# A change to a kernel

A Trainium2 kernel in Tile. Each change is traced through the code before it is run; then its result is given, and at the end why.

## The inputs

From the reference program:

~~~python
D_MODEL = 1024
BATCH = 1
SEQ = 512
DEPTH = 2
N_A_LAYERS = DEPTH // 2
N_B_LAYERS = DEPTH - N_A_LAYERS
HEAD_DIM = 64
MIX_WIDTH = D_MODEL
MEM_HEADS = 4
MEM_WIDTH = MEM_HEADS * HEAD_DIM
MAIN_WIDTH = MIX_WIDTH - MEM_WIDTH
CHUNK = 128
A_GROUPS = 6
A_GROUP_DIM = MAIN_WIDTH // A_GROUPS
FOX_HEADS = MAIN_WIDTH // HEAD_DIM
Q_BLOCK = 128
N_MEM = 256
D_FF = -(-8 * D_MODEL // (3 * 256)) * 256
RMS_EPS = 1e-6
LN_EPS = 1e-5
FORGET_BIAS = 4.0
DEPTH_2 = 1
CHUNK_2 = 64
EPS = 1e-6
SWA_HEADS = 16
SWA_KV_HEADS = 2
SWA_HEAD_DIM = 64
SWA_GROUP = SWA_HEADS // SWA_KV_HEADS
SWA_WINDOW = 128
SWA_WIN_CHUNKS = SWA_WINDOW // CHUNK_2
SWA_BLOCK = 128
GLA_HEADS = 4
GLA_KEY_DIM = D_MODEL // 2
GLA_VAL_DIM = D_MODEL
GLA_DK = GLA_KEY_DIM // GLA_HEADS
GLA_DV = GLA_VAL_DIM // GLA_HEADS
GLA_GATE_RANK = 16
GLA_GATE_NORM = 16.0
MEM_HEAD_DIM = 64
MEM_WIDTH_2 = MEM_HEADS * MEM_HEAD_DIM
D_FF_2 = -(-(8 * D_MODEL) // (3 * 256)) * 256
IN_COLS = int(sum(IN_SIZES))
def setup_inputs(seed=0):
    out = dict(first_inputs(seed))
    for name, value in second_inputs(seed + 1).items():
        if name != "x":
            out[name + "_2"] = value
    return out
def setup_inputs(seed=0):
    import zlib
    import numpy as np
    out = dict(_drawn_inputs(seed))
    spreads = {}
    factors = {'ln_mem': 4.836,
     'ln_v_b': 5.597,
     'b_forget': 26.472,
     'norm_mix_w_2': 8.0,
     'b_gate_2': 8.0,
     'attn_sinks_2': 8.0,
     'gla_gate_b_2': 6.169,
     'gla_norm_w_2': 8.0,
     'norm_mem_q_w_2': 8.0,
     'norm_mem_kv_w_2': 8.0,
     'norm_ffn_w_2': 7.768,
     'norm_final_w_2': 8.067}
    for name, (base, spread) in spreads.items():
        noise = np.random.default_rng([zlib.crc32(name.encode()), seed]).standard_normal(out[name].shape)
        drawn = base * np.exp(spread * noise) if base else spread * noise
        out[name] = jnp.asarray(drawn.astype(out[name].dtype))
    for name, factor in factors.items():
        out[name] = (out[name] * factor).astype(out[name].dtype)
    return out
~~~

## The kernel

This version passes the check below. Parts that the changes do not touch are left out, as marked.

~~~python
from contextlib import ExitStack
import numpy as np
import concourse.bass as bass
import concourse.tile as tile
from concourse import mybir
from concourse._compat import with_exitstack
from concourse.masks import make_identity
F32 = mybir.dt.float32
F32R = mybir.dt.float32r
BF16 = mybir.dt.bfloat16
AF = mybir.ActivationFunctionType
ALU = mybir.AluOpType
AX = mybir.AxisListType
PSUM = bass.MemoryType.PSUM
D = 1024
S = 512
NMEM = 256
MAIN = 768
FF = 2816
KT = 8
FT = FF // 128
FH = FT // 2
RMS_EPS = 1e-6
LN_EPS = 1e-5
BIG = 2.0 ** 100
HALVES = ((0, 256), (256, 512))
LNEXP, EXPTANH = "natural_log_exp_and_others", "exp_and_others"
SILU, GELU = "silu_and_others", "gelu_apprx_tanh_and_others"
GAINS = ["mix_pre0", "mix_pre1", "mix_post0", "mix_post1", "ffn_pre0", "ffn_pre1", "ffn_post0",
         "ffn_post1", "mem0", "mem1", "shared", "mix2", "memq2", "memkv2", "ffn2", "final2"]
GC = {n: 8 * i for i, n in enumerate(GAINS)}
C_BGATE = 8 * len(GAINS)
C_BGLA = C_BGATE + 16
C_GNORM = C_BGLA + 4
NCOL = C_GNORM + 2
class Job:
    def __init__(self, key, ap, kw, nk, lo):
        self.key, self.ap, self.kw, self.nk, self.lo = key, ap, kw, nk, lo
        self.grouped = None
        self.raw = None
        self.parts = None
def drain(g):
    for _ in g:
        pass
def chain(*gs):
    for g in gs:
        yield from g
# ... lines 48 to 50 left out
        for _ in range(na):
# ... lines 52 to 56 left out
        for _ in range(nb):
# ... lines 58 to 63 left out
class Net:
    RAW = 4
    def __init__(self, ctx, tc, A):
        self.tc, self.nc, self.A = tc, tc.nc, A
        self.const = ctx.enter_context(tc.tile_pool(name="const", bufs=1))
        self.rawp = ctx.enter_context(tc.tile_pool(name="raw", bufs=self.RAW))
        self.tiny = ctx.enter_context(tc.tile_pool(name="tiny", bufs=3))
        self.big = ctx.enter_context(tc.tile_pool(name="big", bufs=88))
        self.psp = ctx.enter_context(tc.tile_pool(name="psum", bufs=8, space=PSUM))
        self.n = 0
        self.jobs = []
        self.ahead = 2
        self.act_set = None
        self.di = self.si = self.ui = 0
    def name(self, s):
        self.n += 1
        return f"{s}_{self.n}"
    def T(self, s="t", dt=F32):
        return self.big.tile([128, 512], dt, tag="t", name=self.name(s))
    def R(self, s="r"):
        return self.T(s, F32R)
    def P(self, s="p"):
        return self.psp.tile([128, 512], F32, tag="p", name=self.name(s))
    def Y(self, w, s="y", tag=None):
        return self.tiny.tile([128, w], F32, tag=tag or f"y{w}", name=self.name(s))
    def mm(self, out, lhsT, rhs, start, stop):
        self.nc.tensor.matmul(out=out, lhsT=lhsT, rhs=rhs, start=start, stop=stop)
    def mm3(self, out, wh, wl, ah, al, start, stop):
        self.mm(out, wh, ah, start, False)
        self.mm(out, wh, al, False, False)
        self.mm(out, wl, ah, False, stop)
    def tr(self, out, in_):
        self.nc.tensor.transpose(out, in_, self.ident)
    def act(self, out, in_, func=AF.Copy, **kw):
        self.nc.scalar.activation(out=out, in_=in_, func=func, **kw)
    def tt(self, out, in0, in1, op, eng=None):
        (eng or self.nc.vector).tensor_tensor(out=out, in0=in0, in1=in1, op=op)
    def add(self, out, a, b, eng=None):
        self.tt(out, a, b, ALU.add, eng)
    def mul(self, out, a, b, eng=None):
        self.tt(out, a, b, ALU.mult, eng)
    def sub(self, out, a, b, eng=None):
        self.tt(out, a, b, ALU.subtract, eng)
    def stt(self, out, in0, scalar, in1, op0, op1):
        self.nc.vector.scalar_tensor_tensor(out=out, in0=in0, scalar=scalar, in1=in1, op0=op0, op1=op1)
    def ts(self, out, in0, s1, s2=None, op0=ALU.mult, op1=None):
        if s2 is None:
            self.nc.vector.tensor_scalar(out=out, in0=in0, scalar1=s1, scalar2=None, op0=op0)
        else:
            self.nc.vector.tensor_scalar(out=out, in0=in0, scalar1=s1, scalar2=s2, op0=op0, op1=op1)
    def copy_r(self, out, in_):
        self.nc.sync.dma_start(out=out.bitcast(F32), in_=in_.bitcast(F32))
    def table(self, *names):
        if self.act_set not in names:
            self.act_set = names[0]
            self.nc.scalar.preload_act_table_set(names[0])
    def split(self, hi, lo, src, eng=None):
        self.act(hi, src)
        self.sub(lo, src, hi.bitcast(F32), eng)
    def split_new(self, src, s="s", eng=None):
        hi, lo = self.R(s + "h"), self.R(s + "l")
        self.split(hi, lo, src, eng)
        return hi, lo
    def g(self, name, k):
        c = GC[name] + k
        return self.gains[:, c:c + 1]
    def job(self, key, ap, kw, nk, lo="v"):
        self.jobs.append(Job(key, ap, kw, nk, lo))
    def _dma(self):
        j = self.jobs[self.di]
        self.di += 1
        n = j.kw * j.nk
        j.raw = self.rawp.tile([128, 1024], F32, tag="raw", name=self.name("raw"))
        self.nc.sync.dma_start(out=j.raw[:, :n], in_=j.ap)
    def _split(self):
# ... lines 139 to 142 left out
        eng = self.nc.gpsimd if j.lo == "g" else None
# ... lines 144 to 151 left out
        j.raw = None
    def prefetch(self, splits):
        while self.si < min(len(self.jobs), splits):
            while self.di < min(len(self.jobs), self.si + self.RAW):
                self._dma()
            self._split()
        while self.di < min(len(self.jobs), self.si + self.RAW):
            self._dma()
    def use(self, key):
        j = self.jobs[self.ui]
        assert j.key == key, (j.key, key)
        self.ui += 1
        n = min(self.ui + self.ahead, len(self.jobs))
        while n < len(self.jobs) and self.jobs[n - 1].grouped and self.jobs[n].grouped == self.jobs[n - 1].grouped:
            n += 1
        self.prefetch(n)
        parts, j.parts = j.parts, None
        return parts
    def proj(self, outs, a, evac, toks=((0, S),), step=2, order=None):
        ws = []
        for keys in outs:
            w = []
            for key in keys:
                w += self.use(key)
            ws.append(w)
        order = order or list(range(len(a)))
        cnt = 0
        for t0, t1 in toks:
            pss = [self.P("pj") for _ in ws]
            for k in order:
                ah, al = a[k]
                for i, w in enumerate(ws):
                    self.mm3(pss[i][:, t0:t1], w[k][0], w[k][1], ah[:, t0:t1], al[:, t0:t1],
                             k == order[0], k == order[-1])
                    cnt += 1
                    if cnt % step == 0:
                        yield
            for i in range(len(ws)):
                evac(i, pss[i], t0, t1)
            yield "end"
    def rchain(self, acc_list, t0, t1, r):
        self.rchain_end(self.rchain_start(acc_list, t0, t1, r))
    def rchain_start(self, acc_list, t0, t1, r):
        return self.rchain_act(self.rchain_sum(acc_list, t0, t1), r)
    def rchain_sum(self, acc_list, t0, t1):
        ps = self.P("ss")
        c = slice(t0, t1)
        n = len(acc_list)
        for i, a in enumerate(acc_list):
            self.mm(ps[:, c], self.ones, a, i == 0, i == n - 1)
        return ps, c
    def rchain_act(self, state, r):
        ps, c = state
        v, l = self.T("v"), self.T("l")
        self.table(LNEXP)
        self.act(l[:, c], ps[:, c], AF.Ln, scale=1.0 / D, bias=self.eps6)
        self.act(l[:, c], l[:, c], AF.Exp, scale=-0.5)
        self.act(v[:, c], ps[:, c], AF.Identity, scale=1.0 / D, bias=self.eps6)
        return v, l, r, c
    def rchain_end(self, state):
        v, l, r, c = state
        t = self.T("t")
        self.stt(t[:, c], l[:, c], -0.5, l[:, c], ALU.mult, ALU.mult)
        self.mul(t[:, c], t[:, c], v[:, c])
        self.stt(r[:, c], t[:, c], 1.5, l[:, c], ALU.add, ALU.mult)
    def rtok(self, r, out, n=4):
        ps = self.P("rt")
        for i in range(n):
            self.tr(ps[:, i * 128:(i + 1) * 128], r[:, i * 128:(i + 1) * 128])
        self.nc.vector.tensor_copy(out=out.rearrange("p (n o) -> p n o", o=1),
                                   in_=ps.rearrange("p (n c) -> p n c", c=128)[:, :n, 0:1])
    def small_rsqrt(self, out, v, w):
        l, t = self.Y(w), self.Y(w)
        self.table(LNEXP)
        self.act(l, v, AF.Ln)
        self.act(l, l, AF.Exp, scale=-0.5)
        self.stt(t, l, -0.5, l, ALU.mult, ALU.mult)
        self.mul(t, t, v)
        self.stt(out, t, 1.5, l, ALU.add, ALU.mult)
    def pre_split(self, k, gname, hl, c):
        hi, lo = hl
        self.act(hi[:, c], self.h[k][:, c], scale=self.g(gname, k))
        self.stt(lo[:, c], self.h[k][:, c], self.g(gname, k), hi[:, c].bitcast(F32), ALU.mult, ALU.subtract)
    def sq_acc(self, acc, src, c, first, eng=None):
        if first:
            self.act(acc[:, c], src, AF.Square)
        else:
            t = self.T("sq")
            self.act(t[:, c], src, AF.Square)
            self.add(acc[:, c], acc[:, c], t[:, c], eng or self.nc.gpsimd)
    def new_a(self, n=KT):
        return [(self.R("ah"), self.R("al")) for _ in range(n)]
    def setup(self):
        nc, c = self.nc, self.const
        self.gains = c.tile([128, NCOL], F32, name="gains")
        nc.sync.dma_start(out=self.gains, in_=self.A["cols"])
        self.ident = c.tile([128, 128], F32, name="ident")
        make_identity(nc, self.ident)
        self.ones = c.tile([128, 128], F32, name="ones")
        nc.vector.memset(self.ones, 1.0)
        self.eps6 = c.tile([128, 1], F32, name="eps6")
        nc.vector.memset(self.eps6, RMS_EPS)
        self.identb = c.tile([128, 128], BF16, name="identb")
        nc.vector.tensor_copy(out=self.identb, in_=self.ident)
        self.maskb = c.tile([128, 128], BF16, name="maskb")
        m = self.T("mask")
        nc.vector.memset(m[:, :128], 0.0)
        nc.gpsimd.affine_select(out=m[:, :128], in_=m[:, :128], pattern=[[-1, 128]], compare_op=ALU.is_ge,
                                fill=-BIG, base=0, channel_multiplier=1)
        nc.vector.tensor_copy(out=self.maskb, in_=m[:, :128])
        self.halfb = c.tile([128, 18], F32, name="halfb")
    def late_setup(self):
        self.ts(self.halfb[:, :16], self.gains[:, C_BGATE:C_BGATE + 16], 0.5)
        self.ts(self.halfb[:, 16:18], self.gains[:, C_GNORM:C_GNORM + 2], 0.5)
    def build_jobs(self):
        A = self.A
        def stat(key, name, n0, n1, nk=KT, lo="v", base=None):
            base = n0 if base is None else base
            for n in range(n0, n1):
                self.job((key, n - base, 0), A[name][n][:, :nk * 128], 128, nk, lo)
        def mov(key, name, w, per, lo="v"):
            for k0 in range(0, KT, per):
                self.job((key, k0), A[name][:, k0 * w:(k0 + per) * w], w, per, lo)
        def ffn(key, g, u, d):
            for half in range(2):
                for i in range(half * FH, half * FH + FH):
                    stat((key, "g", i), g, i, i + 1)
                    if i == 1:
                        group(3)
                    stat((key, "u", i), u, i, i + 1)
                    if i == 1:
                        group(4)
                for n in range(KT):
                    k0 = half * FH
                    for ci, m in enumerate((8, 3)):
                        self.job((key, "d", half, n, ci), A[d][n][:, k0 * 128:(k0 + m) * 128], 128, m)
                        k0 += m
                if half == 1:
                    group(4)
        def group(n):
            for j in self.jobs[-n:]:
                j.grouped = len(self.jobs)
        stat("mk0", "w_mk0", 0, 2)
        mov("mv0", "w_mv0", 256, 4)
        stat("qm0", "w_in_a", 12, 14)
        mov("va", "w_va", 384, 2)
# ... lines 298 to 327 left out
        stat("qa0", "w_in2", 0, 4)
        stat("qa1", "w_in2", 4, 8)
        for n in range(8):
            stat(("gb", n), "w_in2", 42 + n, 43 + n, lo="g")
            stat(("go", n), "w_go", n, n + 1, lo="g")
        for n in range(8):
            stat(("ga", n), "w_in2", 34 + n, 35 + n)
            stat(("ao", n), "w_ao", n, n + 1)
        stat("mo", "w_mo", 0, 3)
        group(3)
        stat("mo", "w_mo", 3, 8, base=0)
        stat("mq2", "w_mq2", 0, 2)
        stat("mk2", "w_mk2", 0, 2)
        mov("mv2", "w_mv2", 256, 4)
        stat("mmo", "w_mmo", 0, 8, nk=2)
        group(8)
        ffn("f2", "w_g2", "w_u2", "w_d2")
    def mem_load(self, name):
        ts = []
        for i in range(4):
            t = self.T("mem")
            self.nc.sync.dma_start(out=t, in_=self.A[name][:, i * 512:(i + 1) * 512])
            ts.append(t)
        return ts
    def mem_norm(self, mem):
        acc = self.T("macc")
        for i in range(4):
            self.sq_acc(acc, mem[i], slice(0, 512), i == 0, self.nc.vector)
        r = self.T("rmem")
        rt = self.const.tile([128, 2], F32, name=self.name("rmt"))
        done = []
        def get(tok):
            if not done:
                self.rchain([acc[:, 0:256], acc[:, 256:512]], 0, 256, r)
                done.append(0)
            if tok and len(done) == 1:
                self.rtok(r, rt, 2)
                done.append(1)
            return rt if tok else r
        return get
    def mem_split(self, mem, gname):
        a = []
        for i in range(4):
            hi, lo = self.R("mh"), self.R("ml")
            for e in range(2):
                c = slice(e * 256, (e + 1) * 256)
                g = self.g(gname, 2 * i + e)
                self.act(hi[:, c], mem[i][:, c], scale=g)
                self.stt(lo[:, c], mem[i][:, c], g, hi[:, c].bitcast(F32), ALU.mult, ALU.subtract)
                a.append((hi[:, c], lo[:, c]))
        return a
    def mem_k(self, key, a, r, out):
        def evac(i, ps, t0, t1):
            x = self.T("mkx")
            self.mul(x[:, :256], ps[:, :256], r(False)[:, :256])
            kh, kl = self.R("KH"), self.R("KL")
            for e in range(2):
                c = slice(e * 256, e * 256 + 256)
                self.k_stack(kh[:, c], kl[:, c], x[:, :256], e)
                out.append((kh[:, c], kl[:, c]))
        yield from self.proj([[(key, i, 0)] for i in range(2)], a, evac, toks=((0, 256),))
    def k_stack(self, kh, kl, x, e):
        s = slice(e * 64, e * 64 + 64)
        o = slice(64 - e * 64, 128 - e * 64)
        self.act(kh[s], x[s])
        self.copy_r(kh[o], kh[s])
        self.sub(kl[s], x[s], kh[s].bitcast(F32))
        self.copy_r(kl[o], kl[s])
    def q_stack(self, q, x, e):
        s = slice(e * 64, e * 64 + 64)
        o = slice(64 - e * 64, 128 - e * 64)
        self.act(q[s], x[s])
        self.sub(q[o], x[s], q[s].bitcast(F32))
    def mem_v(self, key, a, r, out):
        pss = [self.P("mv") for _ in range(2)]
        for k0 in (0, 4):
            w = self.use((key, k0))
            for i in range(4):
                k = k0 + i
                for tt in range(2):
                    c = slice(tt * 128, tt * 128 + 128)
                    ah, al = a[k]
                    wh, wl = w[i]
                    self.mm3(pss[tt][:, :256], ah[:, c], al[:, c], wh, wl, k == 0, k == 7)
                if i % 2:
                    yield
        for tt in range(2):
            v = self.R("mvc")
            self.v_stack(v.rearrange("p (h c) -> p h c", c=128), pss[tt][:, :256], r(True)[:, tt:tt + 1])
            out.append(v)
        yield
    def v_stack(self, out, ps, r):
        p = ps.rearrange("p (h c) -> p h c", c=64)
        self.act(out[:, :, 0:64], p, scale=r)
        self.stt(out[:, :, 64:128], p, r, out[:, :, 0:64].bitcast(F32), ALU.mult, ALU.subtract)
    def pv_evac(self, ps, dst, e):
        t = self.T("pvt")
        self.act(t[0:64], ps[64:128])
        self.add(dst[e * 64:e * 64 + 64], ps[0:64], t[0:64])
    def mem_attn(self, q, K, V, dst):
        st = {}
        def stage_a(h):
            self.table(LNEXP, EXPTANH)
            kh, kl = K[h]
            nm, sm = self.Y(4, tag="nm"), self.Y(4, tag="sm")
            pt = []
            for b in range(2):
                ps = self.P("mq")
                for i in range(2):
                    c = slice((2 * b + i) * 128, (2 * b + i + 1) * 128)
                    o = ps[:, i * 256:(i + 1) * 256]
                    self.mm(o, q[h][:, c], kh, True, False)
                    self.mm(o, q[h][:, c], kl, False, True)
                self.nc.vector.tensor_reduce(out=nm[:, 2 * b:2 * b + 2], in_=ps.rearrange("p (i k) -> p i k", k=256),
                                             axis=AX.X, op=ALU.max, negate=True)
                p = self.T("mp")
                for i in range(2):
# ... lines 445 to 449 left out
        def stage_n(h):
            pt, sm = st[h]
            rc = self.Y(4, tag="rc")
            self.nc.vector.reciprocal(out=rc, in_=sm)
            for j in range(4):
                p = pt[j // 2][:, (j % 2) * 256:(j % 2) * 256 + 256]
                self.ts(p, p, rc[:, j:j + 1])
        def stage_b(h):
            pt, _ = st[h]
            r = []
            for s in range(2):
                ps = self.P("mt")
                for j in range(4):
                    self.tr(ps[:, j * 128:(j + 1) * 128],
                            pt[j // 2][:, (j % 2) * 256 + s * 128:(j % 2) * 256 + s * 128 + 128])
                r.append(self.split_new(ps, "pT"))
            st[h] = r
        def stage_c(h):
            r = st.pop(h)
            ps = self.P("mo")
            for s in range(2):
                v = V[s][:, h * 128:(h + 1) * 128]
                self.mm(ps, v, r[s][0], s == 0, False)
                self.mm(ps, v, r[s][1], False, s == 1)
            self.pv_evac(ps, dst[h // 2], h % 2)
# ... lines 475 to 478 left out
            if 0 <= n - 1 < 4:
                stage_b(n - 1)
                yield
            if n < 4:
                stage_n(n)
            if 0 <= n - 2 < 4:
                stage_c(n - 2)
                yield
    def mproj(self, key, w, per, a, evac):
        pss = [self.P("mp") for _ in range(4)]
        for k0 in range(0, KT, per):
            ws = self.use((key, k0))
            for i in range(per):
                k = k0 + i
                ah, al = a[k]
                wh, wl = ws[i]
                for tt in range(4):
                    c = slice(tt * 128, tt * 128 + 128)
                    self.mm3(pss[tt][:, :w], ah[:, c], al[:, c], wh, wl, k == 0, k == KT - 1)
                    if tt % 2:
                        yield
        for tt in range(4):
            evac(tt, pss[tt])
        yield
    def out_post(self, groups, a, part, gpost, gnext, order=None, lead=4):
        y = [None] * KT
        acc = self.T("yacc")
        last_sq = {}
        r = self.T("rpost")
        def evac(j, ps, t0, t1):
            c = slice(t0, t1)
            if y[j] is None:
                y[j] = self.T("y")
            if part is None:
                self.act(y[j][:, c], ps[:, c])
                src = ps[:, c]
            else:
                self.add(y[j][:, c], ps[:, c], part[j][:, c])
                src = y[j][:, c]
            if j == KT - 1:
                last_sq[t0] = self.T("sqy")
                self.act(last_sq[t0][:, c], src, AF.Square)
            else:
                self.sq_acc(acc, src, c, j == 0, self.nc.vector if j == KT - 2 else None)
        j0 = 0
        for grp in groups[:-1]:
            yield from self.proj(grp, a, lambda i, ps, t0, t1, j0=j0: evac(j0 + i, ps, t0, t1), order=order)
            j0 += len(grp)
        late = []
        def evac_last(i, ps, t0, t1):
            if t0 == 0:
                evac(j0 + i, ps, t0, t1)
            else:
                late.append((j0 + i, ps, t0, t1))
        gen = self.proj(groups[-1], a, evac_last, toks=HALVES, order=order)
        for v in gen:
            yield
            if v == "end":
                break
        for _ in range(lead):
            next(gen)
            yield
        c = HALVES[0]
        self.rchain([x[:, c[0]:c[1]] for x in (acc, last_sq[0])], *c, r)
        yield from gen
        self.a = self.new_a()
        self.acc = self.T("hacc")
        self._post = (y, acc, last_sq, r, gpost, gnext)
        self.post_half(0, 0, 4)
        for args in late:
            evac(*args)
    def post_half(self, half, k0, k1):
        y, acc, last_sq, r, gpost, gnext = self._post
        c = slice(*HALVES[half])
        for k in range(k0, k1 + 1):
            if k < k1:
                t = self.T("pt")
                self.stt(t[:, c], y[k][:, c], self.g(gpost, k), r[:, c], ALU.mult, ALU.mult)
                self.add(self.h[k][:, c], self.h[k][:, c], t[:, c], self.nc.gpsimd if k in (1, 4, 6) else None)
            if k > k0:
                self.pre_split(k - 1, gnext, self.a[k - 1], c)
                self.sq_acc(self.acc, self.h[k - 1][:, c], c, k == 1)
    def with_post(self, gen, n=4):
        ahead, self.ahead = self.ahead, 0 if n < 12 else self.ahead
        for i, v in enumerate(gen):
            if i == n:
                y, acc, last_sq, r, gpost, gnext = self._post
                c = HALVES[1]
                st = self.rchain_sum([x[:, c[0]:c[1]] for x in (acc, last_sq[c[0]])], *c)
                self.post_half(0, 4, 6)
                st = self.rchain_act(st, r)
                self.post_half(0, 6, KT)
                self.rchain_end(st)
                self.post_half(1, 0, KT)
                self._post = None
                self.ahead = ahead
                self.prefetch(self.ui + ahead)
            yield v
    def lazy_r(self, acc):
        r = self.T("rpre")
        done = []
        def get(t0, t1):
            if not any(d0 <= t0 and t1 <= d1 for d0, d1 in done) and sum(d1 - d0 for d0, d1 in done) < S:
                done.append((t0, t1))
                self.rchain([acc[:, t0:t1]], t0, t1, r)
            return r
        return get
    def ffn_body(self, key, a, rget, first, halves, part_add=None):
        part = [None] * KT
        for half in range(2):
            hid = [None] * FH
            gate, up = {}, {}
            def ev(kind, i, ps, t0, t1):
                r = rget(t0, t1)
                c = slice(t0, t1)
                if kind == "g":
                    if i not in gate:
                        gate[i] = self.T("gate")
                    x = gate[i]
                    self.mul(x[:, c], ps[:, c], r[:, c])
                    if t1 == S:
                        self.table(SILU)
                        self.act(x, x, AF.Silu)
                else:
                    if i not in up:
                        up[i] = self.T("up")
                    u = up[i]
                    self.mul(u[:, c], ps[:, c], r[:, c])
                    if t1 == S:
                        self.mul(u, u, gate.pop(i), self.nc.gpsimd)
                        hid[i - half * FH] = self.split_new(up.pop(i), "h")
            todo = [(kind, i) for i in range(half * FH, half * FH + FH) for kind in "gu"]
            grps = []
            if half == 0:
                grps.append(todo[:first])
                todo = todo[first:]
            grps += [[x] for x in todo]
            for gi, grp in enumerate(grps):
                toks = HALVES if half == 0 and gi == 0 and halves else ((0, S),)
                yield from self.proj([[((key, k, i), 0, 0)] for k, i in grp], a,
                                     lambda q, ps, t0, t1, grp=grp: ev(*grp[q], ps, t0, t1), toks=toks)
            if half == 1:
                self.table(LNEXP)
                self.hid, self.part = hid, part
                return
            def evd(n, ps):
                part[n] = self.T("part")
                if part_add is None:
                    self.act(part[n], ps)
                else:
                    self.add(part[n], ps, part_add[n])
            for n in range(KT):
                yield from self.proj([self.down_keys(key, 0, n)], hid, lambda i, ps, t0, t1, n=n: evd(n, ps))
    def down_keys(self, key, half, n):
        return [(key, "d", half, n, c) for c in range(2)]
    def out_groups(self, key):
        return [[[(key, n, 0)] for n in g] for g in ([0, 1, 2], [3], [4], [5], [6, 7])]
    def down_groups(self, key):
        return [[self.down_keys(key, 1, n) for n in g] for g in ([0], [1], [2], [3], [4], [5], [6, 7])]
    def in_order(self, gen):
        with self.tc.manual_schedule(engines={mybir.EngineType.PE}):
            drain(gen)
    def ffn(self, key, gpost, gnext, pre=()):
        body = self.ffn_body(key, self.a, self.lazy_r(self.acc), 3, True)
        drain(self.with_post(chain(pre, body), 12 if pre else 4))
        self.a = None
        hid, part = self.hid, self.part
        self.hid = self.part = None
        drain(self.out_post(self.down_groups(key), hid, part, gpost, gnext))
    def layer0(self):
        nc, A = self.nc, self.A
        mem = self.mem_load("memT")
        self.prefetch(0)
        self.h = []
        for k in range(KT):
            t = self.T("h")
            nc.sync.dma_start(out=t, in_=A["xT"][k])
            self.h.append(t)
        am = self.mem_split(mem, "mem0")
        K0, V0 = [], []
        rm = []
        gen = self.mem_k("mk0", am, lambda tok: rm[0](tok), K0)
        next(gen)
        rm = [self.mem_norm(mem)]
        next(gen)
        a = self.new_a()
        acc = self.T("hacc")
        for k in range(KT):
            self.pre_split(k, "mix_pre0", a[k], slice(0, S))
            self.sq_acc(acc, self.h[k], slice(0, S), k == 0)
            if k % 2:
                next(gen)
        drain(gen)
        rm = rm[0]
        rget = self.lazy_r(acc)
        drain(self.mem_v("mv0", am, rm, V0))
        Q = []
        def evac_q(i, ps, t0, t1):
            x = self.T("qx")
            self.stt(x, ps, 0.125, rget(0, S), ALU.mult, ALU.mult)
            for e in range(2):
                q = self.R("qs")
                self.q_stack(q, x, e)
                Q.append(q)
        gen = self.proj([[("qm0", i, 0)] for i in range(2)], a, evac_q)
        next(gen)
        lnw, bsp, wsp = {}, [], []
        for i in range(2):
            for nm in ("ln_v_g", "ln_v_b"):
                t = self.T("lnv")
                nc.sync.dma_start(out=t[:, :384], in_=A[nm][:, i * 384:(i + 1) * 384].partition_broadcast(128))
                lnw[nm, i] = t[:, :384]
            t = self.T("bsp")
            nc.sync.dma_start(out=t[:, :384], in_=A["b_sp"][:, i * 384:(i + 1) * 384].partition_broadcast(128))
            bsp.append(t)
            t = self.T("wsp")
            nc.sync.dma_start(out=t[:, :384], in_=A["w_sp"][:, i * 384:(i + 1) * 384])
            t3 = t[:, :384].rearrange("p (g t) -> p g t", t=128)
            nc.gpsimd.affine_select(out=t3, in_=t3, pattern=[[0, 3], [1, 128]], compare_op=ALU.is_ge, fill=0.0,
                                    base=0, channel_multiplier=-1)
            wsp.append(t)
        drain(gen)
        r = rget(0, S)
        rt = self.const.tile([128, 4], F32, name="rt0")
        vg = [[self.T("vg") for _ in range(2)] for _ in range(4)]
        def evac_v(i):
            def f(tt, ps):
                if i == 0 and tt == 0:
                    self.rtok(r, rt)
                self.table(GELU)
                self.act(vg[tt][i][:, :384], ps[:, :384], AF.Gelu_apprx_tanh, scale=rt[:, tt:tt + 1])
            return f
        mixm = [self.T("mixm") for _ in range(2)]
        vgen = chain(self.mproj("va", 384, 2, a, evac_v(0)), self.mproj("vb", 384, 2, a, evac_v(1)))
        for _ in range(5):
            next(vgen)
        drain(weave(vgen, self.mem_attn(Q, K0, V0, mixm), 2, 1))
        ws = []
        for i in range(2):
# ... lines 718 to 720 left out
        mv = self.const.tile([128, 4, 2], F32, name="mv")
        rs = self.const.tile([128, 4], F32, name="lnrs")
        vn = [[None] * 2 for _ in range(4)]
        def ln_stats():
            for tt in range(4):
                s = self.tiny.tile([128, 2, 6], F32, tag="bst", name=self.name("bst"))
                for i in range(2):
                    nc.vector.bn_stats(out=s[:, i, :], in_=vg[tt][i][:, :384])
                nc.vector.bn_aggr(out=mv[:, tt, :], in_=s)
            vv = self.Y(4, tag="lnvv")
            self.ts(vv.rearrange("p (t o) -> p t o", o=1), mv[:, :, 1:2], LN_EPS, op0=ALU.add)
            self.small_rsqrt(rs, vv, 4)
        def ln_apply(tt):
            for i in range(2):
                v = vg[tt][i][:, :384]
                self.ts(v, v, mv[:, tt, 0:1], rs[:, tt:tt + 1], ALU.subtract, ALU.mult)
                self.mul(v, v, lnw["ln_v_g", i])
                self.add(v, v, lnw["ln_v_b", i], nc.gpsimd)
            for i in range(2):
                hi, lo = self.R("vnh"), self.R("vnl")
                self.split(hi[:, :384], lo[:, :384], vg[tt][i][:, :384])
                vn[tt][i] = (hi, lo)
        mix = [None] * KT
        u = [None] * 6
        def evac_u(n, ps):
            u[n] = self.T("u")
            self.mul(u[n], ps, r)
            self.table(GELU)
            self.act(u[n], u[n], AF.Gelu_apprx_tanh)
        def spatial(g):
            ps = self.P("sp")
            i, o = g // 3, (g % 3) * 128
            wh, wl = (w[:, o:o + 128] for w in ws[i])
            for c in range(4):
                vh, vl = (v[:, o:o + 128] for v in vn[c][i])
                self.mm3(ps[:, c * 128:(c + 1) * 128], vh, vl, wh, wl, True, True)
            sp = self.T("sp")
            b = bsp[i][:, o:o + 128].rearrange("p (o t) -> p o t", o=1).to_broadcast([128, 4, 128])
            self.add(sp.rearrange("p (c t) -> p c t", t=128), ps.rearrange("p (c t) -> p c t", t=128), b)
            self.mul(sp, sp, u[g], nc.gpsimd if g < 5 else None)
            mix[g] = self.split_new(sp, "mix")
        def gating():
            ln_stats()
            yield
            for tt in range(4):
                ln_apply(tt)
                yield
            for i in range(2):
                mix[6 + i] = self.split_new(mixm[i], "mix")
                yield
            for g in range(6):
                spatial(g)
                yield
        ug = chain(*[self.proj([[("u", n, 0)]], a, lambda i, ps, t0, t1, n=n: evac_u(n, ps)) for n in range(6)])
        drain(weave(ug, gating(), 3, 1))
        return mix, mem, rm
    def fox_logf(self, f):
        nc = self.nc
        z = f.rearrange("p t h -> p (t h)")
        e, u, l = (self.Y(48) for _ in range(3))
        self.table(LNEXP)
        self.act(e, z, AF.Abs)
        self.act(e, e, AF.Exp, scale=-1.0)
# ... lines 784 to 790 left out
        cc = self.const.tile([128, 2, 512], F32R, name="cc")
# ... lines 792 to 795 left out
        one, c = self.T("one"), self.T("c")
        nc.vector.memset(one[0:12], 1.0)
        nc.vector.tensor_tensor_scan(out=c[0:12], data0=one[0:12], data1=ps[0:12], initial=0.0,
                                     op0=ALU.mult, op1=ALU.add)
        self.split(cc[0:12, 0, :], cc[0:12, 1, :], c[0:12])
    def layer1(self, K1, V1):
        nc, A = self.nc, self.A
# ... lines 803 to 806 left out
        Q = []
        def ev(kind, n, ps, t0, t1):
            r = rget(t0, t1)
            c = slice(t0, t1)
            if kind == "qm1":
                if n not in xm:
                    xm[n] = self.T("qmx")
                x = xm[n]
            else:
                if q[n] is None:
                    q[n] = self.T("q")
                x = q[n]
# ... lines 819 to 825 left out
        g0 = self.proj([[(k, n, 0)] for k, n in first], a,
                       lambda i, ps, t0, t1: ev(*first[i], ps, t0, t1), toks=HALVES)
        drain(self.with_post(g0))
        rest = chain(*[self.proj([[("q1", n, 0)]], a, lambda i, ps, t0, t1, n=n: ev("q1", n, ps, t0, t1))
                       for n in range(1, 6)])
        def ssplit(s):
            for k in range(KT):
                self.pre_split(k, "shared", s[k], slice(0, S))
                yield
        mixm = [self.T("mixm") for _ in range(2)]
        for _ in range(9):
# ... lines 837 to 840 left out
        for _ in range(3):
# ... lines 842 to 846 left out
        rt = self.const.tile([128, 4], F32, name="rt1")
        self.rtok(r, rt)
        V = [[self.R("fv") for _ in range(3)] for _ in range(4)]
        f = self.const.tile([128, 4, 12], F32, name="fz")
        bf = self.const.tile([128, 12], F32, name="bf")
        nc.sync.dma_start(out=bf, in_=A["b_forget"].partition_broadcast(128))
        def vev(tt, ps, h0, p0, n):
            while n:
                slot, o = h0 // 4, h0 % 4
                m = min(n, 4 - o)
                self.v_stack(V[tt][slot].rearrange("p (h c) -> p h c", c=128)[:, o:o + m, :],
                             ps[:, p0:p0 + m * 64], rt[:, tt:tt + 1])
                h0, p0, n = h0 + m, p0 + m * 64, n - m
        def evb(tt, ps):
            self.stt(f[:, tt, :], ps[:, 384:396], rt[:, tt:tt + 1], bf, ALU.mult, ALU.add)
            vev(tt, ps, 6, 0, 6)
        q2 = [self.R("q2") for _ in range(4)]
        k2 = [self.R("k2") for _ in range(4)]
        def aug_init():
            for i in range(4):
                rows = slice(64 - (i % 2) * 64, 128 - (i % 2) * 64)
                for t, row, val in ((q2[i], 32, -1.0), (k2[i], 0, 1.0)):
                    z = self.T("z")
                    nc.gpsimd.memset(z[rows], 0.0)
                    nc.gpsimd.memset(z[rows][row:row + 2], val)
                    self.act(t[rows], z[rows])
                    yield
# ... lines 874 to 879 left out
        HALF = ((A0, B0), (B0, A0))
        qst = {}
        def qprep(n):
            b = (2 * n) % 4
            qs, ql = [self.R("qs") for _ in range(2)], self.R("ql")
            for e, (rows, other) in enumerate(HALF):
                self.act(qs[e][rows], q[n][rows])
                self.sub(ql[rows], q[n][rows], qs[e][rows].bitcast(F32), nc.gpsimd)
                self.copy_r(q2[b + e][rows], qs[e][rows])
                self.copy_r(qs[e][other], ql[rows])
                self.copy_r(q2[b + e][other][0:2], cc[0][2 * n + e:2 * n + e + 1])
            qst[n] = qs
        def kproj(n):
            def evac(i, ps, t0, t1):
                b = (2 * n) % 4
                x = self.T("kx")
                self.mul(x, ps, r)
                kh = [self.R("kh") for _ in range(2)]
                for e, (rows, other) in enumerate(HALF):
                    self.act(kh[e][rows], x[rows])
                    self.act(kh[e][other], x[rows])
                    self.sub(k2[b + e][rows], x[rows], kh[e][rows].bitcast(F32))
                    self.copy_r(k2[b + e][other][32:34], cc[0][2 * n + e:2 * n + e + 1])
                stacks[n] = kh
            yield from self.proj([[("fk", n, 0)]], s, evac)
        st = {}
        LOC = {0: (0, 0), 2: (0, 128), 1: (1, 0), 3: (2, 0)}
        TLOC = {0: (0, 0), 3: (1, 0), 1: (1, 128), 2: (2, 0)}
# ... lines 908 to 929 left out
        def stage_n(h):
            pt, sm = st[h]
            rc = self.Y(4, tag="rc")
            nc.vector.reciprocal(out=rc, in_=sm)
            for i in range(4):
                bk, o = LOC[i]
                p = pt[bk][:, o:o + (i + 1) * 128]
                self.ts(p, p, rc[:, i:i + 1])
# ... lines 938 to 1001 left out
    def layer2(self):
        nc, A = self.nc, self.A
# ... lines 1004 to 1006 left out
        def evk(n, ps, t0, t1):
            c = slice(t0, t1)
            if kx[n] is None:
                kx[n] = self.T("kx")
            self.mul(kx[n][:, c], ps[:, c], rget(t0, t1)[:, c])
# ... lines 1012 to 1015 left out
        rt = self.const.tile([128, 4], F32, name="rt2")
# ... lines 1017 to 1022 left out
        alr = self.const.tile([128, 4, 16], F32, name="alr")
        def put(tt, c0, p0, n, ps):
            while n:
                sl, o = divmod(c0, 512)
                m = min(n, 512 - o)
                hi, lo = v[tt][sl]
                self.act(hi[:, o:o + m], ps[:, p0:p0 + m], scale=rt[:, tt:tt + 1])
                self.stt(lo[:, o:o + m], ps[:, p0:p0 + m], rt[:, tt:tt + 1], hi[:, o:o + m].bitcast(F32),
                         ALU.mult, ALU.subtract)
                c0, p0, n = c0 + m, p0 + m, n - m
        def vce(tt):
            return vc[tt // 2][:, (tt % 2) * 256:(tt % 2) * 256 + 256]
        def vco(tt):
            return vo[tt // 2][:, (tt % 2) * 256:(tt % 2) * 256 + 256]
        def evc(tt, ps):
            self.ts(alr[:, tt, :], ps[:, 384:400], rt[:, tt:tt + 1])
            put(tt, 768, 0, 256, ps)
            self.v_stack(vce(tt).rearrange("p (h c) -> p h c", c=128), ps[:, 256:384], rt[:, tt:tt + 1])
# ... lines 1041 to 1045 left out
        aend = self.const.tile([128, 4, 8], F32, name="aend")
# ... lines 1047 to 1097 left out
        def transposes():
            for tt in range(4):
                ps = self.P("kt")
                for g in range(4):
                    self.tr(ps[:, g * 128:(g + 1) * 128], kx[g][:, tt * 128:(tt + 1) * 128])
                kd[tt] = self.split_new(ps, "kd")
                yield
        gen = chain(self.mproj("gva", 384, 2, a, lambda tt, ps: put(tt, 0, 0, 384, ps)),
                    self.mproj("gvb", 384, 2, a, lambda tt, ps: put(tt, 384, 0, 384, ps)))
        for _ in range(5):
# ... lines 1108 to 1110 left out
        def evq(n, ps):
            x = self.T("gqx")
            self.stt(x, ps, 128.0 ** -0.5, r, ALU.mult, ALU.mult)
            qc[n] = []
            for i in range(2):
                qq = self.R("qc")
                q4 = qq.rearrange("p (c e t) -> p c e t", e=2, t=64)
                x3 = x[:, i * 256:(i + 1) * 256].rearrange("p (c t) -> p c t", t=64)
                self.act(q4[:, :, 0, :], x3)
                self.sub(q4[:, :, 1, :], x3, q4[:, :, 0, :].bitcast(F32))
                qc[n].append(qq)
        gq = chain(*[self.proj([[("gq", n, 0)]], a, lambda i, ps, t0, t1, n=n: evq(n, ps)) for n in range(4)])
        for _ in range(3):
# ... lines 1124 to 1126 left out
        def evg(n, ps):
            gx, th = self.T("gx"), self.T("th")
            self.mul(gx, ps, r)
            self.table(EXPTANH)
            self.act(th, gx, AF.Tanh, scale=0.5)
            self.stt(gx, th, 1.0, gx, ALU.add, ALU.mult)
            sil[n] = gx
# ... lines 1134 to 1175 left out
        def gla():
            for c in range(9):
                if c < 8:
                    gla_kv(c)
                    yield
                if c:
                    gla_o(c - 1)
                    yield
        ogT = [None] * 8
        def gla_norm():
            ss = self.const.tile([128, 4, 4], F32, name="gss")
            rs = self.const.tile([128, 16], F32, name="grs")
# ... lines 1188 to 1211 left out
        KA = []
        def evka(i, ps, t0, t1):
            x = self.T("kax")
            self.mul(x, ps, r)
            for e in range(2):
                kh, kl = self.R("KH"), self.R("KL")
                self.k_stack(kh, kl, x, e)
                KA.append((kh, kl))
# ... lines 1220 to 1234 left out
        gen = chain(gg, self.proj([[("ka", 0, 0)]], a, evka),
                    *[self.proj([[("qa0", n, 0)]], a, lambda i, ps, t0, t1, n=n: evqa(n, ps)) for n in range(4)])
        drain(weave(gen, chain(gla(), gla_norm()), 2, 1))
        sink = self.const.tile([128, 8], F32, name="sink")
        nsink = self.const.tile([128, 8], F32, name="nsink")
# ... lines 1240 to 1244 left out
        def width(c):
            return (c + 1 - max(0, c - 2)) * 64
# ... lines 1247 to 1276 left out
        def sw_n(u):
            w = width(u % 8)
            pt, sm, sk = st[u]
            self.add(sm, sm, sk)
            rc = self.Y(4, tag="rc")
            nc.vector.reciprocal(out=rc, in_=sm)
            for j in range(4):
                p = pt[j // 2][:, (j % 2) * 256:(j % 2) * 256 + w]
                self.ts(p, p, rc[:, j:j + 1])
        def sw_parts(c):
            if c < 2:
                return [(width(c), 0, vce(0))]
            if c % 2 == 0:
                return [(128, 0, vce((c - 2) // 2)), (64, 128, vce(c // 2))]
            return [(128, 0, vco((c - 3) // 2)), (64, 128, vco((c - 1) // 2))]
# ... lines 1292 to 1342 left out
        def ev_gate(c, n, ps):
            t = self.T("gt")
            self.mul(t, ps, r)
            self.table(EXPTANH)
            self.act(t, t, AF.Tanh, scale=0.5, bias=self.halfb[:, c:c + 1])
            th[n] = t
        def ev_go(n, ps):
            mg[n] = th.pop(n)
            self.stt(mg[n], mg[n], 1.0, ps, ALU.add, ALU.mult)
        def ev_ao(n, ps):
            t = th.pop(n)
            self.stt(t, t, 1.0, ps, ALU.add, ALU.mult)
            self.add(t, t, mg[n], nc.gpsimd)
            mgs[n] = self.split_new(t, "mg")
        def filler():
            for n in range(4):
                yield from self.proj([[("qa1", n, 0)]], a, lambda i, ps, t0, t1: evqa(4 + n, ps))
            for n in range(8):
                yield from self.proj([[(("gb", n), 0, 0)]], a, lambda i, ps, t0, t1: ev_gate(8 + n, n, ps))
                yield from self.proj([[(("go", n), 0, 0)]], ogT, lambda i, ps, t0, t1: ev_go(n, ps))
        self.ahead = 1
        fill = filler()
        for _ in range(6):
# ... lines 1366 to 1371 left out
        mem = self.mem_load("mem2T")
        nxt = self.new_a()
        acc = self.T("hacc")
        def ev_res(j, ps, scale, gname, nxt, acc):
            if scale is None:
                self.add(self.h[j], ps, self.h[j])
            else:
                self.stt(self.h[j], ps, scale, self.h[j], ALU.mult, ALU.add)
            self.pre_split(j, gname, nxt[j], slice(0, S))
            self.sq_acc(acc, self.h[j], slice(0, S), j == 0, nc.vector if j >= 6 else None)
# ... lines 1382 to 1390 left out
        def evq2(i, ps, t0, t1):
            x = self.T("qx")
            self.stt(x, ps, 0.125, rq, ALU.mult, ALU.mult)
            for e in range(2):
                q = self.R("qs")
                self.q_stack(q, x, e)
                Q.append(q)
        gen = self.proj([[("mq2", i, 0)] for i in range(2)], nxt, evq2)
        for _ in range(3):
# ... lines 1400 to 1407 left out
        self.acc = self.T("hacc")
# ... lines 1409 to 1413 left out
        acc = self.T("facc")
# ... lines 1415 to 1417 left out
        def evac(j, ps, t0, t1):
            c = slice(t0, t1)
            if xf[j] is None:
                xf[j] = self.T("xf")
            self.add(xf[j][:, c], ps[:, c], self.part[j][:, c])
            if j == KT - 1:
                sql[t0] = self.T("sqf")
                self.act(sql[t0][:, c], xf[j][:, c], AF.Square)
            else:
                self.sq_acc(acc, xf[j][:, c], c, j == 0, nc.vector if j == KT - 2 else None)
        def fin(t0, t1):
            c = slice(t0, t1)
            self.rchain([acc[:, c], sql[t0][:, c]], t0, t1, r)
            for k in range(KT):
                o = self.T("o")
                self.stt(o[:, c], xf[k][:, c], self.g("final2", k), r[:, c], ALU.mult, ALU.mult)
                nc.sync.dma_start(out=self.A["out"][k][:, c], in_=o[:, c])
        j0 = 0
        groups = self.down_groups("f2")
# ... lines 1437 to 1439 left out
        gen = self.proj(groups[-1], self.hid, lambda i, ps, t0, t1: evac(j0 + i, ps, t0, t1), toks=HALVES)
# ... lines 1441 to 1443 left out
        for _ in range(4):
# ... lines 1445 to 1451 left out
        mix, mem, rm = self.layer0()
        self.late_setup()
        order = [6, 7, 0, 1, 2, 3, 4, 5]
        gen = self.out_post(self.out_groups("wo0"), mix, None, "mix_post0", "ffn_pre0", order=order)
        for _ in range(14):
            next(gen)
        am = self.mem_split(mem, "mem1")
# ... lines 1459 to 1461 left out
        pre = chain(self.mem_k("mk1", am, rm, K1), self.mem_v("mv1", am, rm, V1))
        self.ffn("f0", "ffn_post0", "mix_pre1", pre)
        mix, tail = self.layer1(K1, V1)
        gen = self.out_post(self.out_groups("wo1"), mix, None, "mix_post1", "ffn_pre1", order=order)
        for _ in tail:
# ... lines 1467 to 1472 left out
def _stat(w):
    K, N = w.shape
    n = N // 128
    return np.ascontiguousarray(w.reshape(K // 128, 128, n, 128).transpose(2, 1, 0, 3).reshape(n, 128, K))
def _mov(w):
    K, N = w.shape
    return np.ascontiguousarray(w.reshape(K // 128, 128, N).transpose(1, 0, 2).reshape(128, -1))
def _pack(i):
    i = {k: np.asarray(v) for k, v in i.items()}
    P = {}
# ... lines 1483 to 1519 left out
def net(ctx, tc, A):
    n = Net(ctx, tc, A)
    with tc.manual_schedule(engines={mybir.EngineType.Activation, mybir.EngineType.SP}):
        n.run()
def kernel(**inputs):
    import concourse.bacc as bacc
    from concourse.bass_utils import run_bass_kernel_spmd
    P = _pack(inputs)
    nc = bacc.Bacc("TRN2", target_bir_lowering=False, num_devices=1)
    A = {k: nc.dram_tensor(k, a.shape, mybir.dt.from_np(a.dtype), kind="ExternalInput").ap() for k, a in P.items()}
    A["out"] = nc.dram_tensor("out", (KT, 128, S), F32, kind="ExternalOutput").ap()
    with tile.TileContext(nc) as tc:
        net(tc, A)
    r = run_bass_kernel_spmd(nc, [P], core_ids=[0])
    o = np.asarray(r.results[0]["out"]).reshape(D, S)
    return np.ascontiguousarray(o.T).reshape(1, S, D)
~~~

## The check

Each version is built for the chip and then run in the instruction-level simulator with its race detector on. The run must end, and the outputs must be finite and agree with the reference within bounds. A version can fail by a data race, a semaphore race, a deadlock, NaN or inf, wrong values, a read of memory that it has not written, or a refusal by the build. The simulator fills memory that was never written with NaN and refuses most reads of bytes that still belong to an earlier tile. Tile gives a tile its slot at its first write; tiles of one tag take their slots in the order in which the code first writes them, while other ready work may be reordered; a deadlock over slots is found when the kernel is built.

## Change 1, to the kernel above

~~~diff
--- before.py
+++ after.py
@@ -349,10 +349,16 @@
             self.nc.sync.dma_start(out=t, in_=self.A[name][:, i * 512:(i + 1) * 512])
             ts.append(t)
         return ts
-    def mem_norm(self, mem):
+    def mem_norm(self, mem, eng=None):
         acc = self.T("macc")
         for i in range(4):
-            self.sq_acc(acc, mem[i], slice(0, 512), i == 0, self.nc.vector)
+            if eng is None:
+                self.sq_acc(acc, mem[i], slice(0, 512), i == 0, self.nc.vector)
+            else:
+                t = self.T("sq") if i else acc
+                self.mul(t, mem[i], mem[i], eng)
+                if i:
+                    self.add(acc, acc, t, eng)
         r = self.T("rmem")
         rt = self.const.tile([128, 2], F32, name=self.name("rmt"))
         done = []
@@ -365,9 +371,9 @@
                 done.append(1)
             return rt if tok else r
         return get
-    def mem_split(self, mem, gname):
+    def mem_split(self, mem, gname, tiles=range(4)):
         a = []
-        for i in range(4):
+        for i in tiles:
             hi, lo = self.R("mh"), self.R("ml")
             for e in range(2):
                 c = slice(e * 256, (e + 1) * 256)
@@ -500,7 +506,7 @@
         for tt in range(4):
             evac(tt, pss[tt])
         yield
-    def out_post(self, groups, a, part, gpost, gnext, order=None, lead=4):
+    def out_post(self, groups, a, part, gpost, gnext, order=None, lead=2):
         y = [None] * KT
         acc = self.T("yacc")
         last_sq = {}
@@ -558,7 +564,7 @@
             if k > k0:
                 self.pre_split(k - 1, gnext, self.a[k - 1], c)
                 self.sq_acc(self.acc, self.h[k - 1][:, c], c, k == 1)
-    def with_post(self, gen, n=4):
+    def with_post(self, gen, n=5):
         ahead, self.ahead = self.ahead, 0 if n < 12 else self.ahead
         for i, v in enumerate(gen):
             if i == n:
@@ -640,38 +646,47 @@
             drain(gen)
     def ffn(self, key, gpost, gnext, pre=()):
         body = self.ffn_body(key, self.a, self.lazy_r(self.acc), 3, True)
-        drain(self.with_post(chain(pre, body), 12 if pre else 4))
+        drain(self.with_post(chain(pre, body), 12 if pre else 5))
         self.a = None
         hid, part = self.hid, self.part
         self.hid = self.part = None
         drain(self.out_post(self.down_groups(key), hid, part, gpost, gnext))
     def layer0(self):
         nc, A = self.nc, self.A
-        mem = self.mem_load("memT")
-        self.prefetch(0)
+        self.table(LNEXP)
+        mem, am = [], []
+        for i in range(4):
+            t = self.T("mem")
+            nc.sync.dma_start(out=t, in_=A["memT"][:, i * 512:(i + 1) * 512])
+            mem.append(t)
+            if i < 2:
+                self._dma()
+        self._dma()
+        self._dma()
         self.h = []
         for k in range(KT):
             t = self.T("h")
             nc.sync.dma_start(out=t, in_=A["xT"][k])
             self.h.append(t)
-        am = self.mem_split(mem, "mem0")
+        for i in range(4):
+            am += self.mem_split(mem, "mem0", (i,))
+            if i < 2:
+                self.prefetch(i + 1)
+        rm = self.mem_norm(mem, nc.gpsimd)
         K0, V0 = [], []
-        rm = []
-        gen = self.mem_k("mk0", am, lambda tok: rm[0](tok), K0)
-        next(gen)
-        rm = [self.mem_norm(mem)]
-        next(gen)
+        gen = chain(self.mem_k("mk0", am, rm, K0), self.mem_v("mv0", am, rm, V0))
+        for _ in range(3):
+            next(gen)
         a = self.new_a()
         acc = self.T("hacc")
-        for k in range(KT):
-            self.pre_split(k, "mix_pre0", a[k], slice(0, S))
-            self.sq_acc(acc, self.h[k], slice(0, S), k == 0)
-            if k % 2:
-                next(gen)
-        drain(gen)
-        rm = rm[0]
         rget = self.lazy_r(acc)
-        drain(self.mem_v("mv0", am, rm, V0))
+        def sq(k):
+            if k % 2 == 0:
+                self.sq_acc(acc, self.h[k], slice(0, S), k == 0)
+            else:
+                t = self.T("sq")
+                self.mul(t, self.h[k], self.h[k])
+                self.add(acc, acc, t, nc.gpsimd)
         Q = []
         def evac_q(i, ps, t0, t1):
             x = self.T("qx")
@@ -680,6 +695,13 @@
                 q = self.R("qs")
                 self.q_stack(q, x, e)
                 Q.append(q)
+        for k in range(KT):
+            self.pre_split(k, "mix_pre0", a[k], slice(0, S))
+            sq(k)
+            next(gen)
+            if k == 4:
+                rm(True)
+        drain(gen)
         gen = self.proj([[("qm0", i, 0)] for i in range(2)], a, evac_q)
         next(gen)
         lnw, bsp, wsp = {}, [], []
~~~

### Trace

1. The diff in order.
 - `mem_norm` gains `eng`: squares and sums on that engine, tag "t" tiles `acc`, `sq`.
 - `mem_split` gains `tiles`, default all four.
 - `out_post`: `lead` 4 to 2, which moves the first-half `rchain` (one PSUM "p" tile).
 - `with_post`: default `n` 4 to 5; `ffn` passes 5 instead of 4.
 - `layer0`: early `table(LNEXP)`; inline mem loads interleaved with four `_dma()`; per-tile `mem_split` with `prefetch(1)` and `prefetch(2)`; `mem_norm` on GpSimd; `mem_k` and `mem_v` chained; new `sq(k)`; `rm(True)` at k == 4.

2. `mem_norm` with `nc.gpsimd`. Trip i=0: `t` is `acc`, and `self.mul(t, mem[i], mem[i], eng)` writes all 512 columns. Trips 1 to 3 write a fresh `sq` tile and add it into `acc`. Is `acc` read before a write? No: the i=0 product covers it. All operands are fp32 SBUF tiles, so the Trainium skill's bar on GpSimd in PSUM does not apply, and the passing code already runs fp32 `mul` and `add` on GpSimd, so these are legal. The layer-2 caller is unprinted, but the default `eng=None` retains the old path.

3. `mem_split(mem, "mem0", (i,))` returns two pairs per call, so `am` has eight entries in the order 0..7, as `a[k]` in `mem_k` needs. `self.g(gname, 2 * i + e)` still uses the true tile number. The "mem1" caller takes the default.

4. Raw ring, 4 slots. SP order: mem0, raw0, mem1, raw1, mem2, mem3, raw2, raw3, h0..h7. This leaves `di`=4. `prefetch(1)`: `di < 0 + 4` is false, one `_split`, `si`=1, then `di < 5` issues raw4. `prefetch(2)` splits job 1 and issues raw5. Can SP and ACT, both in program order, block each other? raw4 waits for job 0's split, which needs raw0, issued earlier on SP. The ACT stream is mem_split 0, split 0, mem_split 1, split 1, and every input of it precedes raw4 on SP. No cycle. The body of `_split` is left out, but its call order against `_dma` is printed.

5. Job order. `build_jobs` gives mk0 (2), mv0 (2), qm0 (2), va. The chained generator calls `use` on mk0 0 and 1, then ("mv0", 0) and ("mv0", 4), then qm0 follows. The first `use` sets `ui`=1 and calls `prefetch(3)`; the second calls `prefetch(4)`. The assertion on the key holds throughout.

6. Generator counts. `mem_k`: 8 k times 2 outputs is 16 counts, 8 yields, plus "end": 9. `mem_v`: 2 per k0, 4, plus 1: 5. Total 14. The code takes 3 + 8 = 11 and drains the rest, so no `StopIteration`.

7. `rm(True)` at k == 4. By then 3 + 5 = 8 nexts have run: all `mem_k` matmuls are issued and its evacuation is not. `done` is empty, so `get` issues `rchain` over 0:256 and sets `done=[0]`; the second test then sees length 1 and runs `rtok(r, rt, 2)`. `rtok` transposes `r[:, 0:256]`, exactly the part written. The ninth next evacuates `mem_k` with `r(False)`, which returns `r`. `mem_v` calls `r(True)`, which returns `rt`, already written. PSUM: 2 (mem_k) + ss + rt = 4 of 8, then 2 for `mem_v`. ACT's Ln waits for the PE sum, which waits for the GpSimd chain over mem tiles; that chain needs nothing later on ACT.

8. Removed lines. `rm = rm[0]` and the lambda are gone; `rm` is now `get` itself, and `return mix, mem, rm` hands a callable to `mem_k("mk1", am, rm, K1)` as before. `mem` is still a list of four tiles.

9. `sq(k)`. At k=0, `sq_acc(..., True)` writes `acc` by Square on ACT. k=1: `mul` on VectorE into fresh `t`, then the add on GpSimd. Even k > 0 goes through `sq_acc` with GpSimd. Eight squares in all, k=7 the last. Is `rget` reached early? `evac_q` first calls it in the qm0 projection, created after `drain(gen)`, so all eight adds precede it in code. `a` is read only by qm0 and later.

10. Table. `table(LNEXP)` sets `act_set`; later `rchain` calls do not reload. Copy, Square and Identity are used under LNEXP in `pre_split`, `sq_acc` and `rchain` elsewhere, and Ln and Exp share that set per the Trainium skill.

11. Tag "t" slots early: h 8, mem 4, `am` 8, sums about 8, weight parts for about four jobs at perhaps four each, `a` 16, evacuation tiles a few. That is near 65 of 88; the exact split count is left out. No long-lived tile was added.

12. `lead=2`. After the first "end", two nexts run, then `rchain`, then `yield from gen`. The second half of out_groups has 8 + 1 yields, of down_groups 11 + 1, so two exist. The lead yields come out of the same generator, so the total (18 for the last wo group) is unchanged, and the unseen consumers around `tail` meet the same count. The rchain inputs `acc` and `last_sq[0]` were written in the first-half evacuation. The first lead next starts both second-half PSUM tiles at cnt 2, before "ss" is first written, so tile order is unchanged too.

13. `n=5`. Question: does the projection read `self.a[4]` before `post_half(0, 4, 6)` writes it? `out_post` ran `post_half(0, 0, 4)`, so only a[0..3] of half 0 are written. With 3 outputs and step 2, the yield with i == 5 is the sixth, at cnt 12. Count 12 belongs to k = 11 // 3 = 3, third output. Thus exactly a[0..3] have been read; cnt 13 would start k=4. It fits with no margin.

14. Other `with_post` users. `layer1` passes `g0` over `first`, whose definition is left out. With n=4 two outputs would have reached cnt 10, k=4, already unwritten, so the passing code has at least 3 there; three or more stay at k ≤ 3. The same holds for an unseen layer-2 call by default. Half 0's evacuation comes after 12 yields, past i == 5, so `rget(0, 256)` sees the complete `self.acc`. `0 if n < 12` still applies for 5; with `pre`, n stays 12.

15. Weighing. The riskiest access is a[4] in `with_post`, closed by step 13's count of 12 matmul triples against `post_half(0, 0, 4)`. The early SP/ACT ordering closes by step 4, and `rm(True)` by step 7. What remains is slot pressure in unprinted sections, where the change adds no tiles. The forecast is a pass.

Verdict before the run: it passes the check (chance of passing: 88 in 100).

### Result

The version passed the check.

## Why change 1 passed

A near version read memory that it had not written, or went out of bounds:

~~~text
RuntimeError: Attempt to read data for sbuf tensor ah_1071_5069 (id: 952) accessed memory that's potentially conflicting with
  - sqy_1056_4979 (line 82, id: 940)
~~~

From that version to this one (the hunks that bear on the fault; 6 others are left out):

~~~diff
--- before.py
+++ after.py
@@ -559,5 +565,5 @@
                 self.pre_split(k - 1, gnext, self.a[k - 1], c)
                 self.sq_acc(self.acc, self.h[k - 1][:, c], c, k == 1)
-    def with_post(self, gen, n=6):
+    def with_post(self, gen, n=5):
         ahead, self.ahead = self.ahead, 0 if n < 12 else self.ahead
         for i, v in enumerate(gen):
@@ -641,5 +647,5 @@
     def ffn(self, key, gpost, gnext, pre=()):
         body = self.ffn_body(key, self.a, self.lazy_r(self.acc), 3, True)
-        drain(self.with_post(chain(pre, body), 12 if pre else 6))
+        drain(self.with_post(chain(pre, body), 12 if pre else 5))
         self.a = None
         hid, part = self.hid, self.part
~~~

The tightest place is `with_post`. `out_post` calls `self.post_half(0, 0, 4)`, so only `a[0]` to `a[3]` are written for the first half. `a[4]` and `a[5]` come from `self.post_half(0, 4, 6)`, run when `i == n`, and the last two from `self.post_half(0, 6, KT)` after it. With three outputs and `step=2`, `n=5` is the sixth yield, 12 `mm3` calls: k = 0 to 3, three each. Nothing unwritten is read.

The near version had `n=6`: the seventh yield, 14 calls, and calls 13 and 14 read `a[4]`. Its message fits. Counting names on from `sqy_1056` in `out_post`, as `last_sq[0]`: two `pj`, `ss`, `v`, `l`, `t`, then `new_a`, so `a[0]`'s `ah` is 1063 and `a[4]`'s is 1071, the tile named. Its slot still held the old square.

The rule is the check's: a tile gets its slot at its first write, and most reads of an earlier tile's bytes are refused. The code supplies the counts. The message does not say which call failed; likely one with three outputs. `lead` and the `layer0` edits are not in this fault.

On a chip. No chip run of this version is shown, and a pass in the simulator leaves that open.

The trace in hindsight. Step 13 decided it: count 12 ends at k = 3, matching `post_half(0, 0, 4)`, and the near run shows that one more yield fails. Step 9 is false in "all eight adds precede": k = 0 writes `acc`, so there are seven adds. Step 12 is false in "at cnt 2": `cnt` is not reset between halves, so for the last wo group that yield comes at 18; its tile order stands. Step 10's "later `rchain` calls do not reload" holds only until another set is loaded, as by `self.table(GELU)`. Step 11's "near 65 of 88" rests on a guess about `_split`. Step 14 inferred the length of the left-out `first`. The pass settles both doubts.

To carry over: when a producer's remaining writes are delayed by a count of the consumer's yields, multiply yields by the step, divide by the outputs per operand, and compare the highest operand index read with the last one already written in code order.
